# A change to a kernel

A Trainium2 kernel in raw Bass. Each change is traced through the code before it is run; then its result is given, and at the end why.

## The inputs

From the reference program:

~~~python
D_MODEL = 1024
BATCH = 1
SEQ = 1024
DEPTH = 1
DEC_BATCH = 8
DEC_SEQ = 16
PAST_LEN = 512
CHUNK = 64
Q_BLOCK = 128
EPS = 1e-6
D_FF = 2816
MLA_HEADS = 8
Q_LORA = 384
KV_LORA = 256
NOPE_DIM = 64
ROPE_DIM = 32
MLA_V_DIM = 64
ROPE_THETA = 10000.0
FOX_HEADS = 8
FOX_HEAD_DIM = 64
FOX_W = FOX_HEADS * FOX_HEAD_DIM
MIX_W = MLA_HEADS * MLA_V_DIM + FOX_W
IN_COLS = Q_LORA + KV_LORA + ROPE_DIM + 3 * FOX_W + FOX_HEADS
kernel_name = "mla_fox_macaron_streaming_step"
_drawn_inputs = setup_inputs
def setup_inputs(seed: int = 0) -> dict:
    key = jax.random.key(seed)
    ks = jax.random.split(key, 32)
    f32 = jnp.float32
    def nrm(k, shape, scale=1.0):
        return jax.random.normal(k, shape, f32) * scale
    def gain(k, n):
        return 1.0 + 0.02 * jax.random.normal(k, (DEPTH, n), f32)
    return {
        "x_prompt": nrm(ks[0], (BATCH, SEQ, D_MODEL)),
        "x_sample": nrm(ks[1], (DEC_BATCH, DEC_SEQ, D_MODEL)),
        "cache_mla_ckv": nrm(ks[2], (DEPTH, DEC_BATCH, PAST_LEN, KV_LORA)),
        "cache_mla_krope": nrm(ks[3], (DEPTH, DEC_BATCH, PAST_LEN, ROPE_DIM)),
        "cache_fox_k": nrm(ks[4], (DEPTH, DEC_BATCH, PAST_LEN, FOX_HEADS, FOX_HEAD_DIM)),
        "cache_fox_v": nrm(ks[5], (DEPTH, DEC_BATCH, PAST_LEN, FOX_HEADS, FOX_HEAD_DIM)),
        "cache_fox_logf": jax.nn.log_sigmoid(3.0 + nrm(ks[6], (DEPTH, DEC_BATCH, PAST_LEN, FOX_HEADS))),
        "g_ffn1_pre": gain(ks[7], D_MODEL),
        "g_ffn1_post": gain(ks[8], D_MODEL),
        "w_ffn1_gu": nrm(ks[9], (DEPTH, D_MODEL, 2 * D_FF), D_MODEL ** -0.5),
        "w_ffn1_down": nrm(ks[10], (DEPTH, D_FF, D_MODEL), D_FF ** -0.5),
        "g_mix_pre": gain(ks[11], D_MODEL),
        "g_mix_post": gain(ks[12], D_MODEL),
        "w_in": nrm(ks[13], (DEPTH, D_MODEL, IN_COLS), D_MODEL ** -0.5),
        "b_forget": 3.0 + 0.1 * nrm(ks[14], (DEPTH, FOX_HEADS)),
        "g_q_latent": gain(ks[15], Q_LORA),
        "w_q_up": nrm(ks[16], (DEPTH, Q_LORA, MLA_HEADS * (NOPE_DIM + ROPE_DIM)), Q_LORA ** -0.5),
        "g_kv_latent": gain(ks[17], KV_LORA),
        "w_kv_up": nrm(ks[18], (DEPTH, KV_LORA, MLA_HEADS * (NOPE_DIM + MLA_V_DIM)), KV_LORA ** -0.5),
        "w_out": nrm(ks[19], (DEPTH, MIX_W, D_MODEL), MIX_W ** -0.5),
        "g_ffn2_pre": gain(ks[20], D_MODEL),
        "g_ffn2_post": gain(ks[21], D_MODEL),
        "w_ffn2_gu": nrm(ks[22], (DEPTH, D_MODEL, 2 * D_FF), D_MODEL ** -0.5),
        "w_ffn2_down": nrm(ks[23], (DEPTH, D_FF, D_MODEL), D_FF ** -0.5),
    }
def setup_inputs(seed=0):
    import zlib
    import numpy as np
    out = dict(_drawn_inputs(seed))
    spreads = {}
    factors = {'g_ffn1_pre': 3.283,
     'g_ffn1_post': 4.945,
     'g_mix_post': 11.92,
     'g_q_latent': 8.0,
     'g_kv_latent': 3.02,
     'g_ffn2_pre': 21.505,
     'g_ffn2_post': 34.792,
     'cache_fox_logf': 4.089}
    for name, (base, spread) in spreads.items():
        noise = np.random.default_rng([zlib.crc32(name.encode()), seed]).standard_normal(out[name].shape)
        drawn = base * np.exp(spread * noise) if base else spread * noise
        out[name] = __import__('jax').numpy.asarray(drawn.astype(out[name].dtype))
    for name, factor in factors.items():
        out[name] = (out[name] * factor).astype(out[name].dtype)
    return out
~~~

## The kernel

This version passes the check below. Parts that the changes do not touch are left out, as marked.

~~~python
import numpy as np
import concourse.bass as bass
from concourse import mybir
from contextlib import ExitStack
F32, F32R, BF16 = mybir.dt.float32, mybir.dt.float32r, mybir.dt.bfloat16
ACT, ALU, AX = mybir.ActivationFunctionType, mybir.AluOpType, mybir.AxisListType
P = 128
D = 1024
KD = D // P
SEQ, DECB, DECT, PAST = 1024, 8, 16, 512
T = SEQ + DECB * DECT
TT = T // P
PT = SEQ // P
# ... lines 14 to 19 left out
HALF = 512
class Tools:
# ... lines 22 to 33 left out
    def sb(self, name, shape, dt=F32):
        return self.ctx.enter_context(self.nc.sbuf_tensor(f"{self.tag}_{name}", shape, dt))
    def ps(self, name, shape, dt=F32):
        return self.ctx.enter_context(self.nc.psum_tensor(f"{self.tag}_{name}", shape, dt))
    def sem(self, name):
        self.sems.append(self.ctx.enter_context(self.nc.semaphore(f"{self.tag}_{name}")))
        return self.sems[-1]
# ... lines 41 to 57 left out
class Boundary:
    def __init__(self, k, name, acc, acc_ready, ident, xT_hi, xT_lo, post, pre, buffers, flips):
        self.acc, self.acc_ready, self.ident, self.xT_hi, self.xT_lo = acc, acc_ready, ident, xT_hi, xT_lo
        self.post, self.pre, self.flips = post, pre, flips
# ... lines 62 to 81 left out
    def load_and_store(self, sp, end=TT, start=0):
# ... lines 83 to 107 left out
    def dve(self, dve, s):
# ... lines 109 to 122 left out
        for m, t in self.stages(s):
# ... lines 124 to 128 left out
            dst = self.normed_rows[t % 2] if m else self.acc[:, t, :]
# ... lines 130 to 148 left out
def feed_forward(nc, tag, ident, acc, xT_hi, xT_lo, w_gu, w_down, gu_raw, gu_in, rows_of, entry_pre, exit_post, exit_pre, load_next):
    with Tools(nc, tag) as k:
# ... lines 151 to 198 left out
        with k.block() as block:
# ... lines 200 to 273 left out
            def _(dve):
# ... lines 275 to 283 left out
                def down(i, t, first=False):
                    for h in range(2):
                        m = 2 * t + h
                        dst = acc[:, t, h * HALF:h * HALF + HALF]
# ... lines 288 to 357 left out
QL, KVL, ROPE, NOPE, VD = 384, 256, 32, 64, 64
H = 8
FW = H * 64
QW = NOPE + ROPE
# ... lines 362 to 364 left out
QC, KC = QL // P, KVL // P
KH = KD // 2
def load_in_group(sp, raw, w_in, columns, loaded):
    src = w_in.rearrange("(k p) n -> p k n", p=P)
# ... lines 369 to 373 left out
def input_projection(nc, tag, w_in, raw, raw_at, first_in, xT_hi, xT_lo, fox_rows, cq, ckv, gate):
# ... lines 375 to 378 left out
    with Tools(nc, tag) as k:
# ... lines 380 to 393 left out
        with k.block() as block:
# ... lines 395 to 421 left out
            def _(dve):
# ... lines 423 to 426 left out
                for n in range(NG):
                    for t in range(TT):
# ... lines 429 to 436 left out
                        else:
                            dve.tensor_copy(ckv[:, t, :], prod[:, t % R, 0:KVL + ROPE]).then_inc(taken, 1)
# ... lines 439 to 457 left out
def latents(nc, tag, ident, cq, ckv, gate, g_q, g_kv, b_forget, w_q_up, w_kv_up, cos_sin, q_rows, kv_rows, region, krope, logf, ckv_out, krope_out, logf_out):
    R = 3
    HQ = H * QW // 2
    with Tools(nc, tag) as k:
# ... lines 462 to 473 left out
        flip = k.ps("flip", [P, 4, HALF])
# ... lines 475 to 482 left out
        both = ((cq, QL, cqT_hi, cqT_lo, QC), (ckv, KVL, ckvT_hi, ckvT_lo, KC))
        def made_by(t):
            return 2 * (t + 1) + 2 * min(t + 1, PT)
        with k.block() as block:
            @block.sync
            def _(sp):
# ... lines 489 to 497 left out
                sp.dma_start(ckv_out.rearrange("(t p) n -> p t n", p=P), ckv[:, :, 0:KVL]).then_inc(stored, 16)
# ... lines 499 to 506 left out
            def _(act):
                def evacuate(t):
                    for h in range(2):
                        n = made_by(t - 1) + h
                        act.wait_ge(made, n + 1)
                        act.activation(q_rows[:, t, h * HQ:h * HQ + HQ], prod[:, n % 4, 0:HQ], ACT.Copy).then_inc(taken, 1)
                    for h in range(2 if t < PT else 0):
                        n = made_by(t - 1) + 2 + h
                        act.wait_ge(made, n + 1)
                        act.activation(kv_rows[:, t, h * HALF:h * HALF + HALF], prod[:, n % 4, :], ACT.Copy).then_inc(taken, 1)
                def split_high(t):
                    for m, (_, _, hi, _, pieces) in enumerate(both):
# ... lines 519 to 521 left out
                        act.activation(hi[:, t % R, :, :], flip[:, (2 * t + m) % 4, 0:pieces * P].rearrange("p (k n) -> p k n", n=P), ACT.Copy).then_inc(hi_ok, 1)
                for t in range(TT + 2):
                    if t < TT:
                        if t:
                            act.wait_ge(squared, 2 * t)
                        for m, (rows, w, _, _, _) in enumerate(both):
                            act.activation(junk[:, m * QL:m * QL + w], rows[:, t, 0:w], ACT.Square, accum_out=ssq[:, t, m:m + 1]).then_inc(squared, 1)
                        act.wait_ge(mean_ok, 2 * t + 2)
                        act.activation(root[:, t, :], mean[:, t, :], ACT.Sqrt).then_inc(root_ok, 1)
                    for n, (raw, hi) in enumerate(((q_raw, q_hi), (kv_raw, kv_hi))):
                        if t == n:
                            act.wait_ge(w_at[n], 16)
                            act.activation(hi[:, :, :], raw[:, :, :], ACT.Copy).then_inc(w_hi, 1)
# ... lines 535 to 541 left out
                act.activation(e[:, :, :], mag[:, :, :], ACT.Exp, scale=-1.0).then_inc(exped, 1)
                act.wait_ge(exped, 1)
                act.activation(lnp[:, :, :], e[:, :, :], ACT.Ln, bias=1.0).then_inc(lned, 1)
            @block.vector
            def _(dve):
# ... lines 547 to 565 left out
                for t in range(TT + 2):
                    if t < TT:
# ... lines 568 to 575 left out
                        for m, (rows, w, _, _, _) in enumerate(both):
                            gain = (gq_bc, gkv_bc)[m]
                            dve.scalar_tensor_tensor(rows[:, t, 0:w], rows[:, t, 0:w], rstd[:, t, m:m + 1], gain[:, :], ALU.mult, ALU.mult).then_inc(normed, 1)
# ... lines 579 to 583 left out
                    if t == 2:
# ... lines 585 to 590 left out
                        dve.tensor_tensor(krope[:, :, 0:ROPE // 2], rot_k[:, :, 0, :], rot_k[:, :, 1, :], ALU.subtract).then_inc(key_roped, 1)
                        dve.tensor_tensor(krope[:, :, ROPE // 2:ROPE], rot_k[:, :, 2, :], rot_k[:, :, 3, :], ALU.add).then_inc(key_roped, 1)
# ... lines 593 to 631 left out
KROWS = NM + PT
# ... lines 633 to 643 left out
def prompt_attention(nc, tag, ident, ident_bf, mask_bf, kdim, scale, loaded, load_count, stage_head, stage_ops, v_of, o_rows, o_at):
    with Tools(nc, tag) as k:
# ... lines 646 to 652 left out
        nmax = [k.sb(f"nmax{b}", [P, PT, PT]) for b in range(2)]
# ... lines 654 to 657 left out
        scores = k.ps("scores", [P, 2, HALF])
# ... lines 659 to 668 left out
        max_ok = k.sem("max_ok")
        rows_ready = k.sem("rows_ready")
        s_ready = k.sem("s_ready")
        exp_ok = k.sem("exp_ok")
        pv_ok = k.sem("pv_ok")
        inverse_ok = k.sem("inverse_ok")
        o_taken = k.sem("o_taken")
# ... lines 676 to 680 left out
        with k.block() as block:
            @block.gpsimd
            def _(pool):
                for b in range(2):
                    pool.memset(nmax[b][:, :, :], 0.0).then_inc(cleared, 1)
# ... lines 686 to 688 left out
                with pool.Fori(0, PAIRS) as i:
                    for b in range(2):
                        pool.wait_ge(prepared, i * (2 * PREP) + (b + 1) * PREP)
                        stage_head(pool, i * 2 + b, q_st[b], k_st[b], staged)
                        pool.wait_ge(pv_ok, i * (2 * NCH) + (b + 1) * NCH)
                        pool.tensor_copy(v_st[b][:, :, 0:VD], v_of(i * 2 + b)).then_inc(v_staged, 1)
            @block.scalar
            def _(act):
                def exponent(n, b, s):
                    _, _, c0 = CHUNKS[s]
                    w = HALF - c0 % HALF
                    act.wait_ge(s_ready, n * NCH + (s + 1))
                    act.activation(probs[:, s % 2, 0:w], scores[:, s % 2, 0:w], ACT.Exp).then_inc(exp_ok, 1)
                def preparation(n, b, step):
                    for r in PREP_AT.get(step, ()):
                        _, hi, _ = prep_parts(b, r)
                        act.wait_ge(prepared, n * PREP + (2 * PREP + r + 1))
                        act.activation(hi, turn[0:kdim, r % 2, :], ACT.Copy, scale=scale if r % 2 == 0 else 1.0).then_inc(prep_hi, 1)
                    if step in ROWS_AT:
                        g = ROWS_AT[step]
                        act.wait_ge(rows_ready, n * HALVES + (g + 1))
                        act.activation(qT_hi[b][NM:KROWS, g * HALF:g * HALF + HALF], turn[0:PT, g % 2, :], ACT.Copy).then_inc(maxima_hi, 1)
# ... lines 711 to 729 left out
            def _(dve):
                def preparation(n, b, step):
                    for r in PREP_AT.get(step, ()):
                        _, hi, lo = prep_parts(b, r)
                        dve.wait_ge(prep_hi, n * PREP + (r + 1))
                        dve.scalar_tensor_tensor(lo, turn[0:kdim, r % 2, :], scale if r % 2 == 0 else 1.0, plain(hi), ALU.mult, ALU.subtract).then_inc(turn_out[r % 2], 1)
                    for t in MAX_AT.get(step, ()):
                        at = t % 2 * HALF if t < HT else 0
                        dve.wait_ge(rough_ready, n * PT + (t + 1))
                        dve.tensor_reduce(nmax[b][:, t, t:t + 1], rough[:, at:at + (t + 1) * P], axis=AX.X, op=ALU.max, negate=True).then_inc(max_ok, 1)
                    if step in ROWS_AT:
# ... lines 741 to 743 left out
                        dve.tensor_tensor(qT_lo[b][NM:KROWS, cols], turn[0:PT, g % 2, :], plain(qT_hi[b][NM:KROWS, cols]), ALU.subtract).then_inc(turn_out[g % 2], 1)
                def normalise(n, b, h):
                    dve.wait_ge(pv_ok, n * NCH + (2 * NCH + LAST_OF_HALF[h] + 1))
                    dve.reciprocal(inverse[:, b, h, :].unsqueeze(2), out[:, h, :, VD:VD + 1]).then_inc(inverse_ok, 1)
                    dve.wait_ge(inverse_ok, n * HALVES + (h + 1))
                    dve.tensor_tensor(o_rows[:, h * HT:h * HT + HT, bass.ds(n * VD + o_at, VD)], out[:, h, :, 0:VD],
                                      inverse[:, b, h, :].unsqueeze(2).broadcast_to([P, HT, VD]), ALU.mult).then_inc(o_taken, 1)
# ... lines 751 to 757 left out
                def clear(b):
                    for x in (qT_hi, qT_lo, kT_lo, kT_hi):
                        rows = slice(kdim // 32 * 32, KROWS)
                        if x is not kT_hi:
                            dve.memset(plain(x[b][rows, :]), 0.0).then_inc(rows_cleared, 1)
# ... lines 763 to 778 left out
            def _(pe):
                pe.sem_inc(prepared, 2 * PREP)
                pe.sem_inc(exp_ok, 2)
                pe.sem_inc(pv_ok, 2 * NCH)
                for free in (*turn_out, max_ok):
                    pe.sem_inc(free, 1)
                pe.sem_inc(o_taken, HALVES)
                def preparation(n, b, step):
# ... lines 787 to 794 left out
                    for t in MAX_AT.get(step, ()):
# ... lines 796 to 798 left out
                        pe.wait_ge(max_ok, n * PT + (1 + (0 if t < 2 else t - 1 if t < HT else t)))
# ... lines 800 to 808 left out
                    if step in ROWS_AT:
                        g = ROWS_AT[step]
                        pe.wait_ge(turn_out[g % 2], n * PASS + PASS)
                        pe.wait_ge(max_ok, n * PT + (1 + (g + 1) * HT))
# ... lines 813 to 815 left out
                def score(n, b, s):
                    h, t, c0 = CHUNKS[s]
                    w = (h + 1) * HALF - c0
                    if s == 0 or h != CHUNKS[s - 1][0]:
                        pe.wait_ge(turn_out[h % 2], n * PASS + (1 + PASS))
                    pe.wait_ge(exp_ok, n * NCH + (s + 1))
                    diagonal = c0 == t * P
                    last = split_product(pe, scores[:, s % 2, 0:w], kT_hi[b][:, t * P:t * P + P], kT_lo[b][:, t * P:t * P + P],
                                         qT_hi[b][:, c0:c0 + w], qT_lo[b][:, c0:c0 + w], True, not diagonal)
                    if diagonal:
                        last = pe.matmul(scores[:, s % 2, 0:P], mask_bf, ident_bf[:, :], start=False, stop=True)
                    last.then_inc(s_ready, 1)
                def head(n, b, follows):
                    for s, (h, t, c0) in enumerate(CHUNKS):
# ... lines 830 to 835 left out
                        pe.wait_ge(exp_ok, n * NCH + (2 + s + 1))
                        if t == 0:
                            pe.wait_ge(o_taken, n * HALVES + (h + 1))
# ... lines 839 to 842 left out
                        last.then_inc(pv_ok, 1)
# ... lines 844 to 854 left out
def mla_prompt(nc, ident, ident_bf, mask_bf, q_rows, kv_rows, krope, o_rows):
    def stage(pool, n, q_st, k_st, done):
        pool.tensor_copy(q_st[:, :, :], q_rows[:, 0:PT, bass.ds(n * QW, QW)]).then_inc(done, 1)
        pool.tensor_copy(k_st[:, :, 0:NOPE], kv_rows[:, :, bass.ds(n * (NOPE + VD), NOPE)]).then_inc(done, 1)
        pool.tensor_copy(k_st[:, :, NOPE:QW], krope[:, 0:PT, :]).then_inc(done, 1)
# ... lines 860 to 862 left out
def load_fox_rows(sp, fox_rows, rows, loaded):
    for n in range(3):
        sp.dma_start(rows[n][:, :, :], fox_rows[n, 0:SEQ, :].rearrange("(t p) n -> p t n", p=P)).then_inc(loaded, 16)
def fox_prompt(nc, ident, ident_bf, mask_bf, tri, ones, logf, rows, loaded, o_rows):
    scale = 64 ** -0.5
    with Tools(nc, "decay") as k:
        q_decay = k.sb("q_decay", [P, PT, H, 2])
        k_decay = k.sb("k_decay", [P, PT, H, 2])
        with Tools(nc, "cumsum") as c:
# ... lines 872 to 876 left out
            before = c.sb("before", [P, PT, H])
            summed, step = c.sem("summed"), c.sem("step")
            with k.block() as block:
# ... lines 880 to 885 left out
                def _(dve):
# ... lines 887 to 891 left out
                    dve.wait_ge(step, PT)
                    dve.tensor_tensor(cum[:, :, :], within[:, :, :], before[:, :, :], ALU.add).then_inc(step, 1)
                    dve.wait_ge(step, PT + 1)
                    dve.tensor_copy(cum_hi[:, :, :], cum[:, :, :]).then_inc(step, 1)
                    dve.wait_ge(step, PT + 2)
                    dve.tensor_tensor(cum_lo[:, :, :], cum[:, :, :], plain(cum_hi[:, :, :]), ALU.subtract).then_inc(step, 1)
                    dve.wait_ge(step, PT + 3)
# ... lines 899 to 901 left out
        def stage(pool, n, q_st, k_st, done):
            pool.tensor_copy(q_st[:, :, 0:64], rows[0][:, :, bass.ds(n * 64, 64)]).then_inc(done, 1)
            pool.tensor_copy(q_st[:, :, 64:66].unsqueeze(2), q_decay[:, :, bass.ds(n, 1), :]).then_inc(done, 1)
            pool.memset(q_st[:, :, 66:68], 1 / scale).then_inc(done, 1)
            pool.tensor_copy(k_st[:, :, 0:64], rows[1][:, :, bass.ds(n * 64, 64)]).then_inc(done, 1)
            pool.memset(k_st[:, :, 64:66], 1.0).then_inc(done, 1)
            pool.tensor_copy(k_st[:, :, 66:68].unsqueeze(2), k_decay[:, :, bass.ds(n, 1), :]).then_inc(done, 1)
# ... lines 909 to 911 left out
NEW = DECT
CK = PAST // P
KEYS = PAST + NEW
BH = DECB * H
assert BH == 64 and H * NEW == P and PAST % 64 == 0 and NEW <= 64
def sample_setup(nc, ident, q_sample, w_kv_up, select, cache_logf, fox_rows, ckv_out, krope_out, logf_out, s):
    with Tools(nc, "setup") as k:
# ... lines 919 to 924 left out
        fq, fk, cn, kn = k.sb("fq", [P, FW]), k.sb("fk", [P, FW]), k.sb("cn", [P, KVL]), k.sb("kn", [P, ROPE])
        qnT = k.sb("qnT", [NOPE, H, P])
        wkT = k.sb("wkT", [NOPE, H, KVL])
        flip = k.ps("flip", [P, 4, HALF])
        rows_in, regrouped, sel_at, flipped, moved, ready, scanned, absorbed = [k.sem(n) for n in ("rows_in", "regrouped", "sel_at", "flipped", "moved", "ready", "scanned", "absorbed")]
        sel_low, sel_high = s["aug_l"][0:BH, :, :], s["aug_l"][BH:P, :, :]
        with k.block() as block:
            @block.sync
            def _(sp):
                sp.dma_start(logs_in[:, :, :, :], cache_logf.rearrange("b (p r) h -> p b r h", r=CK)).then_inc(rows_in, 16)
                tail = slice(SEQ, T)
                sp.dma_start(fq[:, :], fox_rows[0, tail, :]).then_inc(rows_in, 16)
                sp.dma_start(fk[:, :], fox_rows[1, tail, :]).then_inc(rows_in, 16)
                sp.dma_start(cn[:, :], ckv_out[tail, :]).then_inc(rows_in, 16)
                sp.dma_start(kn[:, :], krope_out[tail, :]).then_inc(rows_in, 16)
                sp.dma_start(s["w_kv"][:, :, :], w_kv_up.rearrange("(k p) n -> p k n", p=P)).then_inc(rows_in, 16)
                sp.dma_start(new_logs[:, :, :], logf_out[tail, :].rearrange("(b t) h -> t b h", t=NEW)).then_inc(rows_in, 16)
# ... lines 942 to 949 left out
            def _(pe):
# ... lines 951 to 955 left out
                for n, rows in ((1, fq), (2, fk)):
                    for c in range(4):
                        last = pe.transpose(flip[:, n, c * P:c * P + P], rows[:, c * P:c * P + P], ident[:, :])
                    last.then_inc(flipped, 1)
                for c in range(KC):
                    pe.transpose(flip[:, 3, c * P:c * P + P], cn[:, c * P:c * P + P], ident[:, :])
                pe.transpose(flip[0:ROPE, 3, KVL:KVL + P], kn[:, :], ident[:, :])
                pe.transpose(flip[0:BH, 3, KVL + P:KVL + P + NEW], new_logs[:, :, :].rearrange("t b h -> t (b h)"), ident[0:NEW, 0:NEW]).then_inc(flipped, 1)
                heads = q_sample[:, :].rearrange("p (h n) -> p h n", n=QW)
                for n in range(4, 8):
                    pe.wait_ge(moved, n - 3)
                    for c in range(4):
                        h = (n % 2) * 4 + c
                        if n < 6:
                            last = pe.transpose(flip[0:NOPE, n % 4, c * P:c * P + P], heads[:, h, 0:NOPE], ident[:, :])
                        else:
                            last = pe.transpose(flip[0:ROPE, n % 4, c * P:c * P + P], heads[:, h, NOPE:QW], ident[:, :])
                    last.then_inc(flipped, 1)
                for n in range(8, 12):
                    pe.wait_ge(moved, n - 3)
                    for c in range(4):
                        h = (n - 8) * 2 + c // 2
                        last = pe.transpose(flip[0:NOPE, n % 4, c * P:c * P + P], s["w_kv"][:, c % 2, h * P:h * P + NOPE], ident[:, :])
                    last.then_inc(flipped, 1)
                for n in range(12, 16):
                    pe.wait_ge(moved, 12 if n == 12 else n - 3)
                    c = (n - 12) // 2
                    for i in range(4):
                        h = n % 2 * 4 + i
                        last = pe.matmul(flip[:, n % 4, i * P:i * P + P], wkT[:, h, c * P:c * P + P], qnT[:, h, :], start=True, stop=True)
                    last.then_inc(flipped, 1)
            @block.vector
            def _(dve):
                dve.wait_ge(rows_in, 112)
                dve.tensor_copy(logs_r[:, :, :, :].rearrange("p r b h -> p b r h"), logs_in[:, :, :, :]).then_inc(regrouped, 1)
                dve.wait_ge(flipped, 1)
                dve.tensor_copy(logs[:, 0:PAST].rearrange("q (p r) -> q r p", r=CK), flip[0:BH, 0, :].rearrange("q (r p) -> q r p", r=CK)).then_inc(moved, 1)
                dve.wait_ge(flipped, 2)
                dve.wait_ge(ready, 1)
                for j in range(2):
                    for c in range(4):
                        src = flip[64 * j:64 * j + 64, 1, c * P:c * P + P].rearrange("p (b t) -> p b t", t=NEW)
                        last = dve.tensor_scalar(s["qbd"][64 * j:64 * j + 64, c, :, (2 * c + j) * NEW:(2 * c + j + 1) * NEW], src, 64 ** -0.5, None, ALU.mult)
                last.then_inc(moved, 1)
                dve.wait_ge(flipped, 3)
                dve.tensor_copy(s["knT"][:, :, :], flip[:, 2, :].rearrange("p (c n) -> p c n", c=4)).then_inc(moved, 1)
                dve.wait_ge(flipped, 4)
                dve.tensor_copy(s["cnT"][:, :, :], flip[:, 3, 0:KVL].rearrange("p (c n) -> p c n", c=KC))
                dve.tensor_copy(s["krnT"][:, :], flip[0:ROPE, 3, KVL:KVL + P])
                dve.tensor_copy(logs[:, PAST:KEYS], flip[0:BH, 3, KVL + P:KVL + P + NEW]).then_inc(moved, 1)
                for n in range(4, 8):
                    dve.wait_ge(flipped, n + 1)
                    hs = slice(n % 2 * 4, n % 2 * 4 + 4)
                    if n < 6:
                        dve.tensor_copy(qnT[:, hs, :], flip[0:NOPE, n % 4, :].rearrange("p (h n) -> p h n", h=4)).then_inc(moved, 1)
                    else:
                        dve.tensor_copy(s["qrT"][:, :, hs, :].rearrange("p b h t -> p h b t"), flip[0:ROPE, n % 4, :].rearrange("p (h b t) -> p h b t", h=4, t=NEW)).then_inc(moved, 1)
                for n in range(8, 12):
                    dve.wait_ge(flipped, n + 1)
                    dve.tensor_copy(wkT[:, (n - 8) * 2:(n - 8) * 2 + 2, :], flip[0:NOPE, n % 4, :].rearrange("p (h n) -> p h n", h=2)).then_inc(moved, 1)
                for n in range(12, 16):
                    dve.wait_ge(flipped, n + 1)
                    c, hs = (n - 12) // 2, slice(n % 2 * 4, n % 2 * 4 + 4)
                    dve.tensor_copy(s["qcT"][:, c, :, hs, :].rearrange("p b h t -> p h b t"), flip[:, n % 4, :].rearrange("p (h b t) -> p h b t", h=4, t=NEW)).then_inc(moved, 1)
                dve.wait_ge(ready, 2)
                dve.wait_ge(moved, 16)
                dve.tensor_tensor_scan(cum[:, :], ones[:, :], logs[:, :], 0.0, ALU.mult, ALU.add).then_inc(scanned, 1)
                dve.wait_ge(scanned, 1)
                dve.tensor_scalar(s["aug_r"][0:BH, :], cum[:, :], -1.0, None, ALU.mult)
                dve.memset(s["aug_r"][BH:P, :], 1.0)
                dve.tensor_copy(s["l_new"][BH:P, :], cum[:, PAST:KEYS]).then_inc(scanned, 1)
                dve.wait_ge(scanned, 2)
                dve.wait_ge(sel_at, 32)
                grid = sel_high.rearrange("q b (h t) -> q (b h) t", t=NEW)
# ... lines 1030 to 1044 stand in the diff
        qa = [k.sb(f"qa{b}", [P, P]) for b in range(2)]
        p_sb = [k.sb(f"p_sb{m}", [P, KEYS]) for m in range(2)]
        pT = [k.sb(f"pT{m}", [P, CK, P]) for m in range(2)]
        pTn = [k.sb(f"pTn{m}", [NEW, P]) for m in range(2)]
        nmax, total, inverse = [k.sb(n, [P, 2, 2]) for n in ("nmax", "total", "inverse")]
        picked = k.sb("picked", [P, H, 64])
        folded = k.sb("folded", [P, 64])
# ... lines 1052 to 1074 stand in the diff
            @block.sync
# ... lines 1076 to 1087 stand in the diff
                    for b in range(2):
                        n = i * 2 + b
                        pool.wait_ge(s_ready, i * 4 + (2 * b + 2))
                        pool.tensor_copy(qc[b][:, :, :].unsqueeze(2), s["qcT"][:, :, bass.ds(n, 1), :, :].rearrange("p c b h t -> p c b (h t)")).then_inc(staged, 1)
                        pool.tensor_copy(qr[b][:, :].unsqueeze(1), s["qrT"][:, bass.ds(n, 1), :, :].rearrange("p b h t -> p b (h t)")).then_inc(staged, 1)
# ... lines 1093 to 1120 stand in the diff
                for b in range(2):
# ... lines 1122 to 1141 stand in the diff
                    dve.wait_ge(folded_ok, n + 1)
                    dve.tensor_tensor(picked[:, :, :], o_ps[:, :].rearrange("p (h d) -> p h d", h=H), head_pick.unsqueeze(2).broadcast_to([P, H, 64]), ALU.mult).then_inc(o_taken, 1)
                    dve.wait_ge(o_taken, n2 + (1 + 2))
# ... lines 1145 to 1151 stand in the diff
                for b in range(2):
# ... lines 1153 to 1202 stand in the diff
                for b in range(2):
                    stream(DECB // 2 - 1, b, b == 0)
        with Tools(nc, "back") as e:
            olT = fk[0][:, :, :].rearrange("p r n -> p (r n)").rearrange("p (c h b t) -> p c h b t", c=KC, h=H, t=NEW)
# ... lines 1207 to 1213 stand in the diff
                def _(sp):
                    load_fox_rows(sp, fox_rows, prompt_rows, prompt_loaded)
                @block.tensor
                def _(pe):
                    for n, (b, m) in enumerate(units):
                        if n >= 2:
                            pe.wait_ge(hopped, n - 1)
                        if m == 0:
                            for c in range(KC):
                                last = pe.transpose(banks[m][:, c * P:c * P + P], o_mla[:, b, c * P:c * P + P], ident[:, :])
                        else:
                            last = pe.transpose(banks[m][0:64, 0:P], o_fox[:, b, :], ident[:, :])
                        last.then_inc(hop, 1)
                    pe.wait_ge(hopped, len(units))
                    for h in range(H):
                        for c in range(KC):
                            pe.matmul(mla_out[:, h * VD:h * VD + VD], olT[:, c, h, :, :].rearrange("p b t -> p (b t)"), s["w_kv"][:, c, h * P + NOPE:h * P + P],
                                      start=(c == 0), stop=(c == KC - 1))
                    for h in range(H):
                        last = pe.transpose(fox_out[:, h * 64:h * 64 + 64], ofT[:, h, :, :].rearrange("p b t -> p (b t)"), ident[0:64, 0:64])
                    last.then_inc(hop, 1)
                @block.vector
                def _(dve):
                    for n, (b, m) in enumerate(units):
                        dve.wait_ge(hop, n + 1)
                        if m == 0:
                            dve.tensor_copy(olT[:, :, :, b, :], banks[m][:, 0:KVL].rearrange("p (c h t) -> p c h t", c=KC, t=NEW)).then_inc(hopped, 1)
# ... lines 1241 to 1248 stand in the diff
        hi = k.sb("hi", [P, KD, D], F32R)
        lo = k.sb("lo", [P, KD, D], F32R)
        raw_at = nc.sbuf_base
        raw = k.sb("raw", [P, RAW, D])
        more_at = nc.sbuf_base
        k.sb("more", [P, 4, D])
        prod = k.ps("prod", [P, 2, HALF])
        flip = k.ps("flip", [P, 2, HALF])
        leave_flip = k.ps("leave_flip", [P, 4, HALF])
        w_at = [k.sem(f"w_at{s}") for s in range(RAW)]
        w_lo = [k.sem(f"w_lo_{n}") for n in ("pool", "dve")]
        w_hi, flipped, hi_ok, lo_ok, made, taken = [k.sem(n) for n in ("w_hi", "flipped", "hi_ok", "lo_ok", "made", "taken")]
        src = w_out.rearrange("(k p) n -> p k n", p=P)
        AFTER = 3
        def row_made(act, t):
            act.wait_ge(taken, 2 * t + 2)
        leave = Boundary(k, "exit", acc, row_made, ident, xT_hi, xT_lo, post, pre,
                         [Region(nc, tag, at, 2 * D * 4) for at in (more_at, more_at + 2 * D * 4, raw_at, raw_at + 2 * D * 4)],
                         [leave_flip[:, n, :] for n in range(4)])
        def split_weight(eng, c):
            eng.wait_ge(w_hi, c + 1)
            eng.tensor_tensor(lo[:, c, :], raw[:, c % RAW, :], plain(hi[:, c, :]), ALU.subtract).then_inc(w_lo[c % 2], 1)
        with k.block() as block:
            @block.sync
            def _(sp):
                for c in range(KD):
                    if c >= RAW:
                        sp.wait_ge(w_lo[c % 2], (c - RAW) // 2 + 1)
                    sp.dma_start(raw[:, c % RAW, :], src[:, c, :]).then_inc(w_at[c % RAW], 16)
                leave.load_first(sp)
                leave.load_and_store(sp, TT - 2)
                sp.wait_ge(made, 2 * TT)
                load_next(sp)
                leave.load_and_store(sp, TT, TT - 2)
            @block.scalar
            def _(act):
                def split_high(t):
                    for h in range(2):
                        act.wait_ge(flipped, 2 * t + h + 1)
                        act.activation(xT_hi[:, 4 * h:4 * h + 4, t * P:t * P + P], flip[:, h, :].rearrange("p (k n) -> p k n", k=4),
                                       ACT.Copy).then_inc(hi_ok, 1)
                split_high(0)
                for c in range(KD):
                    act.wait_ge(w_at[c % RAW], 16 * (c // RAW + 1))
                    act.activation(hi[:, c, :], raw[:, c % RAW, :], ACT.Copy).then_inc(w_hi, 1)
# ... lines 1294 to 1305 left out
            def _(dve):
                def split_low(t):
                    for h in range(2):
                        dve.wait_ge(hi_ok, 2 * t + h + 1)
                        dve.tensor_tensor(xT_lo[:, 4 * h:4 * h + 4, t * P:t * P + P], flip[:, h, :].rearrange("p (k n) -> p k n", k=4),
# ... lines 1311 to 1350 left out
def layer(nc, x_prompt, x_sample, cache_ckv, cache_krope, cache_fk, cache_fv, cache_logf, g1_pre, g1_post, w1_gu, w1_down,
# ... lines 1352 to 1359 left out
    with Tools(nc, "all") as k:
        ident = k.sb("ident", [P, P])
        ident_bf = k.sb("ident_bf", [P, P], BF16)
        mask_bf = k.sb("mask_bf", [P, 2 * P + NEW], BF16)
# ... lines 1364 to 1399 left out
        with Tools(nc, "mix") as m:
            fox_loaded = m.sem("fox_loaded")
            logf, krope = m.sb("logf", [P, TT, H]), m.sb("krope", [P, TT, ROPE])
            with Tools(nc, "lat") as l:
                cq, ckv, gate = l.sb("cq", [P, TT, QL]), l.sb("ckv", [P, TT, KVL + ROPE]), l.sb("gate", [P, TT, H])
# ... lines 1405 to 1410 left out
            with Tools(nc, "dec_all") as d:
# ... lines 1412 to 1416 left out
                free = spare("dec_x")
# ... lines 1418 to 1428 left out
def kernel(**inputs):
# ... lines 1430 to 1462 left out
    y, ckv, krope, fox, logf = (r[f"out_{n}"] for n in outs)
    results = [y[:SEQ].reshape(1, SEQ, D), y[SEQ:].reshape(DECB, DECT, D)]
    for rows, lead in ((slice(0, SEQ), (1, 1, SEQ)), (slice(SEQ, T), (1, DECB, DECT))):
# ... lines 1466 to 1468 left out
~~~

## The check

Each version is built for the chip and then run in the instruction-level simulator with its race detector on. The run must end, and the outputs must be finite and agree with the reference within bounds. A version can fail by a data race, a semaphore race, a deadlock, NaN or inf, wrong values, a read of memory that it has not written, or a refusal by the build. The simulator fills memory that was never written with NaN and refuses most reads of bytes that still belong to an earlier tile. The race detector takes semaphore waits and drains, with what follows from them, as order. Queue order serves between TensorE's matmuls and transposes, except in the row-tile case below; on another engine it does not order a compute instruction's write after an earlier compute instruction's read, whatever the distance. It also counts as data races, when nothing orders them, two engines on one PSUM bank and 32-partition quadrant, reads included; two matmuls from different row tiles of one tiling mode into one bank and quadrant; and two Pool instructions in which different Q7 cores both read or both write the same 16 partitions, the cores being counted from each operand's start partition. A wait on an engine's compute instruction covers its earlier compute instructions. Most reads of SBUF or PSUM bytes last written under another tensor's name are refused, padding included.

## Change 1, to the kernel above

~~~diff
--- before.py
+++ after.py
@@ -1030,15 +1030,16 @@
                 dve.tensor_tensor(grid, grid, s["l_new"][BH:P, :].unsqueeze(1).broadcast_to([BH, BH, NEW]), ALU.mult)
 def sample_attention(nc, ident, ident_bf, mask_bf, head_pick, s, cache_ckv, cache_krope, cache_fk, cache_fv, fox_rows, ckv_out, o_rows, prompt_rows, prompt_loaded):
     with Tools(nc, "dec") as k:
+        ckv_in = [k.sb(f"ckv_in{b}", [P, CK, KVL]) for b in range(2)]
         ckv = [k.sb(f"ckv{b}", [P, CK, KVL]) for b in range(2)]
         kr = [k.sb(f"kr{b}", [P, CK, ROPE]) for b in range(2)]
         fk = [k.sb(f"fk{b}", [P, CK, FW]) for b in range(2)]
         fv = [s["fv0"], s["fv1"]]
         cn = [k.sb(f"cn{b}", [NEW, KVL]) for b in range(2)]
         vn = [k.sb(f"vn{b}", [NEW, FW]) for b in range(2)]
-        ckvT = [k.sb(f"ckvT{b}", [P, KC, PAST]) for b in range(2)]
-        krT = [k.sb(f"krT{b}", [ROPE, PAST]) for b in range(2)]
-        fkT = [k.sb(f"fkT{b}", [P, 4, PAST]) for b in range(2)]
+        ckvT = k.sb("ckvT", [P, KC, PAST])
+        krT = k.sb("krT", [ROPE, PAST])
+        fkT = k.sb("fkT", [P, 4, PAST])
         qc = [k.sb(f"qc{b}", [P, KC, P]) for b in range(2)]
         qr = [k.sb(f"qr{b}", [ROPE, P]) for b in range(2)]
         qf = [k.sb(f"qf{b}", [P, 4, P]) for b in range(2)]
@@ -1052,23 +1053,32 @@
         o_mla = k.sb("o_mla", [P, DECB, KVL])
         o_fox = k.sb("o_fox", [P, DECB, 64])
         flip = k.ps("flip", [P, 2, HALF])
-        scores = [k.ps(f"scores{m}", [P, 2 * HALF]) for m in range(2)]
-        pT_ps = k.ps("pT_ps", [P, HALF])
+        scores = k.ps("scores", [P, 3 * HALF])
+        mla_at, fox_at = 0, 3 * HALF - KEYS
+        pT_ps = k.ps("pT_ps", [P, 2, HALF])
         o_ps = k.ps("o_ps", [P, HALF])
-        cache_in = [k.sem(f"cache_in{b}") for b in range(2)]
+        span = [scores[:, mla_at:mla_at + KEYS], scores[:, fox_at:fox_at + KEYS]]
+        cached_part = [span[0][:, 0:PAST], span[1][:, NEW:KEYS]]
+        new_part = [span[0][:, PAST:KEYS], span[1][:, 0:NEW]]
+        p_cached = [p_sb[0][:, 0:PAST], p_sb[1][:, NEW:KEYS]]
+        p_new = [p_sb[0][:, PAST:KEYS], p_sb[1][:, 0:NEW]]
+        pTn_ps = [scores[0:NEW, HALF + (m + 1) * P:HALF + (m + 2) * P] for m in range(2)]
+        keys_in = [k.sem(f"keys_in{b}") for b in range(2)]
+        values_in = [k.sem(f"values_in{b}") for b in range(2)]
         staged = k.sem("staged")
+        kept = k.sem("kept")
         flip_ready = k.sem("flip_ready")
         flip_ok = [k.sem("flip_ok_act"), k.sem("flip_ok_dve")]
         s_ready = k.sem("s_ready")
-        max_ok, exp_ok, pt_ready, pt_ok = [k.sem(n) for n in ("max_ok", "exp_ok", "pt_ready", "pt_ok")]
+        raw_max, max_ok, exp_ok, pt_ready, pt_ok = [k.sem(n) for n in ("raw_max", "max_ok", "exp_ok", "pt_ready", "pt_ok")]
         pv_ok = k.sem("pv_ok")
         inverse_ok, picked_ok, folded_ok, o_taken = [k.sem(n) for n in ("inverse_ok", "picked_ok", "folded_ok", "o_taken")]
-        LOADS, STAGES, FLIPS = 6, 4, 7
-        def flips(b):
-            out = [([ckv[b][:, r, c * P:c * P + P] for r in range(CK)], ckvT[b][:, c, :], P) for c in range(KC)]
-            out += [([kr[b][:, r, :] for r in range(CK)], krT[b][:, :], ROPE)]
-            out += [([fk[b][:, r, c * P:c * P + P] for r in range(CK)], fkT[b][:, c, :], P) for c in range(4)]
-            return out
+        LOADS, STAGES, FLIPS = 3, 4, 7
+        flips = [([P, c, "ckv"], ckvT[:, c, :]) for c in range(KC)] + [([ROPE, 0, "kr"], krT[:, :])] + [([P, c, "fk"], fkT[:, c, :]) for c in range(4)]
+        def flip_rows(b, g, r):
+            (_, c, what), _ = flips[g]
+            source = {"ckv": ckv_in, "kr": kr, "fk": fk}[what][b]
+            return source[:, r, :] if what == "kr" else source[:, r, c * P:c * P + P]
         def flip_number(b, g):
             return b * FLIPS + g
         with k.block() as block:
@@ -1076,12 +1086,18 @@
             def _(sp):
                 with sp.Fori(0, DECB // 2) as i:
                     for b in range(2):
+                        def cache_of(src):
+                            return src[bass.ds(i * 2 + b, 1), :, :].rearrange("b (p r) n -> p (b r) n", r=CK)
+                        sp.wait_ge(flip_ready, i * (2 * FLIPS) + (b + 1) * FLIPS)
+                        sp.dma_start(kr[b][:, :, :], cache_of(cache_krope)).then_inc(keys_in[b], 16)
+                        sp.dma_start(fk[b][:, :, :], cache_of(cache_fk)).then_inc(keys_in[b], 16)
+                        sp.wait_ge(kept, i * 2 + (b + 1))
+                        sp.dma_start(ckv_in[b][:, :, :], cache_of(cache_ckv)).then_inc(keys_in[b], 16)
                         sp.wait_ge(pv_ok, i * 4 + (2 * b + 2))
-                        for dst, src in ((ckv, cache_ckv), (kr, cache_krope), (fk, cache_fk), (fv, cache_fv)):
-                            sp.dma_start(dst[b][:, :, :], src[bass.ds(i * 2 + b, 1), :, :].rearrange("b (p r) n -> p (b r) n", r=CK)).then_inc(cache_in[b], 16)
+                        sp.dma_start(fv[b][:, :, :], cache_of(cache_fv)).then_inc(values_in[b], 16)
                         new = bass.ds((i * 2 + b) * NEW + SEQ, NEW)
-                        sp.dma_start(cn[b][:, :], ckv_out[new, :]).then_inc(cache_in[b], 16)
-                        sp.dma_start(vn[b][:, :], fox_rows[2, new, :]).then_inc(cache_in[b], 16)
+                        sp.dma_start(cn[b][:, :], ckv_out[new, :]).then_inc(values_in[b], 16)
+                        sp.dma_start(vn[b][:, :], fox_rows[2, new, :]).then_inc(values_in[b], 16)
             @block.gpsimd
             def _(pool):
                 with pool.Fori(0, DECB // 2) as i:
@@ -1093,28 +1109,41 @@
                         pool.tensor_copy(qf[b][:, :, :].unsqueeze(2), s["qbd"][:, :, bass.ds(n, 1), :]).then_inc(staged, 1)
                         pool.tensor_copy(qa[b][:, :].unsqueeze(1), s["aug_l"][:, bass.ds(n, 1), :]).then_inc(staged, 1)
             def take_flips(eng, copy, parity, i2, b):
-                for g, (_, dst, parts) in enumerate(flips(b)):
+                for g, ((parts, _, _), dst) in enumerate(flips):
                     G = flip_number(b, g)
                     if G % 2 == parity:
-                        eng.wait_ge(flip_ready, i2 * (2 * FLIPS) + (G + 1))
+                        eng.wait_ge(flip_ready, i2 * (2 * FLIPS) + (2 * FLIPS + G + 1))
                         copy(dst, flip[0:parts, parity, :]).then_inc(flip_ok[parity], 1)
             @block.scalar
             def _(act):
                 def copy(dst, src):
                     return act.activation(dst, src, ACT.Copy)
+                def keep(i2, b):
+                    act.wait_ge(keys_in[b], i2 * (16 * LOADS) + 16 * LOADS)
+                    act.wait_ge(pv_ok, i2 * 4 + (2 * b + 2))
+                    copy(ckv[b][:, :, :], ckv_in[b][:, :, :]).then_inc(kept, 1)
+                def exponents(i2, b):
+                    act.wait_ge(max_ok, i2 * 4 + (2 * b + 2))
+                    for m in range(2):
+                        act.activation(p_sb[m][:, :], span[m], ACT.Exp, bias=nmax[:, b, m:m + 1],
+                                       scale=QW ** -0.5 if m == 0 else 1.0, accum_out=total[:, b, m:m + 1]).then_inc(exp_ok, 1)
                 def stream(i, b, follows):
-                    n2 = i * 4 + 2 * b
-                    for m in range(2):
-                        act.wait_ge(max_ok, n2 + (m + 1))
-                        act.activation(p_sb[m][:, :], scores[m][:, 0:KEYS], ACT.Exp, bias=nmax[:, b, m:m + 1],
-                                       scale=QW ** -0.5 if m == 0 else 1.0, accum_out=total[:, b, m:m + 1]).then_inc(exp_ok, 1)
                     if follows:
                         take_flips(act, copy, 0, i + b, 1 - b)
-                    for m in range(2):
-                        act.wait_ge(pt_ready, n2 + (m + 1))
-                        act.activation(pT[m][:, :, :], pT_ps[:, :].rearrange("p (r n) -> p r n", r=CK), ACT.Copy)
-                        act.activation(pTn[m][:, :], scores[m][0:NEW, HALF + P:HALF + 2 * P], ACT.Copy).then_inc(pt_ok, 1)
+                    def cached(m):
+                        return copy(pT[m][:, :, :], pT_ps[:, m, :].rearrange("p (r n) -> p r n", r=CK))
+                    act.wait_ge(pt_ready, i * 4 + (2 * b + 1))
+                    cached(0)
+                    act.wait_ge(pt_ready, i * 4 + (2 * b + 2))
+                    copy(pTn[0][:, :], pTn_ps[0])
+                    copy(pTn[1][:, :], pTn_ps[1]).then_inc(pt_ok, 1)
+                    cached(1).then_inc(pt_ok, 1)
+                    if follows:
+                        keep(i + b, 1 - b)
+                        exponents(i + b, 1 - b)
                 take_flips(act, copy, 0, 0, 0)
+                keep(0, 0)
+                exponents(0, 0)
                 with act.Fori(0, DECB // 2 - 1) as i:
                     for b in range(2):
                         stream(i, b, True)
@@ -1122,20 +1151,18 @@
                     stream(DECB // 2 - 1, b, b == 0)
             @block.vector
             def _(dve):
-                def stream(i, b, follows):
-                    n2 = i * 4 + 2 * b
-                    n = i * 2 + b
+                def maxima(i2, b):
                     for m in range(2):
-                        dve.wait_ge(s_ready, n2 + (4 + m + 1))
-                        dve.tensor_reduce(nmax[:, b, m:m + 1], scores[m][:, 0:KEYS], axis=AX.X, op=ALU.max, negate=True).then_inc(max_ok if m else inverse_ok, 1)
+                        dve.wait_ge(s_ready, i2 * 4 + (4 + 2 * b + m + 1))
+                        dve.tensor_reduce(nmax[:, b, m:m + 1], span[m], axis=AX.X, op=ALU.max, negate=True).then_inc(max_ok if m else raw_max, 1)
                         if m == 0:
-                            dve.wait_ge(inverse_ok, n * 2 + 1)
+                            dve.wait_ge(raw_max, i2 * 2 + (b + 1))
                             dve.tensor_scalar(nmax[:, b, 0:1], nmax[:, b, 0:1], QW ** -0.5, None, ALU.mult).then_inc(max_ok, 1)
-                    if follows:
-                        take_flips(dve, dve.tensor_copy, 1, i + b, 1 - b)
+                def outputs(i, b):
+                    n, n2 = i * 2 + b, i * 4 + 2 * b
                     dve.wait_ge(exp_ok, n2 + 2)
                     dve.reciprocal(inverse[:, b, :], total[:, b, :]).then_inc(inverse_ok, 1)
-                    dve.wait_ge(inverse_ok, n * 2 + 2)
+                    dve.wait_ge(inverse_ok, n + 1)
                     dve.wait_ge(pv_ok, n2 + (4 + 1))
                     dve.tensor_scalar(o_mla[:, bass.ds(n, 1), :], o_ps[:, 0:KVL].unsqueeze(1), inverse[:, b, 0:1], None, ALU.mult).then_inc(o_taken, 1)
                     dve.wait_ge(pv_ok, n2 + (4 + 2))
@@ -1145,7 +1172,13 @@
                     dve.tensor_reduce(folded[:, :], picked[:, :, :].rearrange("p h d -> p d h"), axis=AX.X, op=ALU.add).then_inc(picked_ok, 1)
                     dve.wait_ge(picked_ok, n + 1)
                     dve.tensor_scalar(o_fox[:, bass.ds(n, 1), :], folded[:, :].unsqueeze(1), inverse[:, b, 1:2], None, ALU.mult).then_inc(folded_ok, 1)
+                def stream(i, b, follows):
+                    if follows:
+                        take_flips(dve, dve.tensor_copy, 1, i + b, 1 - b)
+                        maxima(i + b, 1 - b)
+                    outputs(i, b)
                 take_flips(dve, dve.tensor_copy, 1, 0, 0)
+                maxima(0, 0)
                 with dve.Fori(0, DECB // 2 - 1) as i:
                     for b in range(2):
                         stream(i, b, True)
@@ -1153,50 +1186,64 @@
                     stream(DECB // 2 - 1, b, b == 0)
             @block.tensor
             def _(pe):
+                pe.sem_inc(flip_ready, 2 * FLIPS)
+                pe.sem_inc(kept, 2)
                 pe.sem_inc(s_ready, 4)
                 pe.sem_inc(pv_ok, 4)
-                for free in (pt_ok, o_taken, folded_ok):
+                for free in (o_taken, folded_ok):
                     pe.sem_inc(free, 1)
-                def transpose_caches(i2, b):
-                    pe.wait_ge(cache_in[b], i2 * (16 * LOADS) + 16 * LOADS)
-                    for g, (rows, _, parts) in enumerate(flips(b)):
+                def transpose_keys(i2, b):
+                    pe.wait_ge(keys_in[b], i2 * (16 * LOADS) + 16 * LOADS)
+                    for g, ((parts, _, _), _) in enumerate(flips):
                         G = flip_number(b, g)
-                        if not isinstance(i2, int) or G // 2:
+                        if not isinstance(i2, int) or G // 2 or i2:
                             pe.wait_ge(flip_ok[G % 2], i2 * FLIPS + G // 2)
                         for r in range(CK):
-                            last = pe.transpose(flip[0:parts, G % 2, r * P:r * P + P], rows[r], ident[:, :])
+                            last = pe.transpose(flip[0:parts, G % 2, r * P:r * P + P], flip_rows(b, g, r), ident[:, :])
                         last.then_inc(flip_ready, 1)
                 def product(out, pairs, more):
                     for c, (w, x) in enumerate(pairs):
                         last = pe.matmul(out, w, x, start=(c == 0), stop=(c == len(pairs) - 1 and not more))
                     return last
-                def stream(i, b, follows):
-                    n, n2 = i * 2 + b, i * 4 + 2 * b
+                def score(i2, b, last_stream=None):
+                    n = i2 * 2 + b
                     new = bass.ds(n * NEW, NEW)
                     pe.wait_ge(staged, n * STAGES + STAGES)
                     for e in range(2):
-                        pe.wait_ge(flip_ok[e], i * FLIPS + ((FLIPS + 1 - e) // 2 if b == 0 else FLIPS))
-                    pe.wait_ge(pt_ok, n2 + 1)
-                    product(scores[0][:, 0:PAST], [(qc[b][:, c, :], ckvT[b][:, c, :]) for c in range(KC)] + [(qr[b][:, :], krT[b][:, :])], False)
-                    product(scores[0][:, PAST:KEYS], [(qc[b][:, c, :], s["cnT"][:, c, new]) for c in range(KC)] + [(qr[b][:, :], s["krnT"][:, new])], False).then_inc(s_ready, 1)
-                    product(scores[1][:, 0:PAST], [(qf[b][:, c, :], fkT[b][:, c, :]) for c in range(4)] + [(qa[b][:, :], s["aug_r"][:, 0:PAST].rearrange("q (p r) -> q r p", r=CK))], False)
-                    product(scores[1][:, PAST:KEYS], [(qf[b][:, c, :], s["knT"][:, c, new]) for c in range(4)] + [(qa[b][:, :], s["aug_r"][:, PAST:KEYS])], True)
-                    pe.matmul(scores[1][:, PAST:KEYS], ident_bf[:, :], mask_bf, start=False, stop=True).then_inc(s_ready, 1)
+                        pe.wait_ge(flip_ok[e], i2 * FLIPS + ((FLIPS + 1 - e) // 2 if b == 0 else FLIPS))
+                    product(cached_part[0], [(qc[b][:, c, :], ckvT[:, c, :]) for c in range(KC)] + [(qr[b][:, :], krT[:, :])], False)
+                    if last_stream is not None:
+                        pe.wait_ge(pt_ok, last_stream + 1)
+                    product(new_part[1], [(qf[b][:, c, :], s["knT"][:, c, new]) for c in range(4)] + [(qa[b][:, :], s["aug_r"][:, PAST:KEYS])], True)
+                    pe.matmul(new_part[1], ident_bf[:, :], mask_bf, start=False, stop=True)
+                    product(new_part[0], [(qc[b][:, c, :], s["cnT"][:, c, new]) for c in range(KC)] + [(qr[b][:, :], s["krnT"][:, new])], False).then_inc(s_ready, 1)
+                    product(cached_part[1], [(qf[b][:, c, :], fkT[:, c, :]) for c in range(4)] + [(qa[b][:, :], s["aug_r"][:, 0:PAST].rearrange("q (p r) -> q r p", r=CK))], False).then_inc(s_ready, 1)
+                def stream(i, b, follows):
+                    n2 = i * 4 + 2 * b
                     if follows:
-                        transpose_caches(i + b, 1 - b)
+                        transpose_keys(i + b, 1 - b)
                     for m in range(2):
                         pe.wait_ge(exp_ok, n2 + (m + 1))
-                        pe.wait_ge(pt_ok, n2 + (1 + m))
                         for r in range(CK):
-                            pe.transpose(pT_ps[:, r * P:r * P + P], p_sb[m][:, r * P:r * P + P], ident[:, :])
-                        pe.transpose(scores[m][0:NEW, HALF + P:HALF + 2 * P], p_sb[m][:, PAST:KEYS], ident[:, :]).then_inc(pt_ready, 1)
-                        pe.wait_ge(pt_ok, n2 + (1 + m + 1))
-                        pe.wait_ge(o_taken, n2 + (1 + m))
+                            last = pe.transpose(pT_ps[:, m, r * P:r * P + P], p_cached[m][:, r * P:r * P + P], ident[:, :])
+                        if m == 0:
+                            last.then_inc(pt_ready, 1)
+                    for m in range(2):
+                        last = pe.transpose(pTn_ps[m], p_new[m], ident[:, :])
+                    last.then_inc(pt_ready, 1)
+                    if follows:
+                        score(i + b, 1 - b, n2)
+                    pe.wait_ge(values_in[b], i * (16 * LOADS) + 16 * LOADS)
+                    pe.wait_ge(kept, i * 2 + (b + 3))
+                    for m in range(2):
+                        pe.wait_ge(pt_ok, n2 + (m + 1))
+                        pe.wait_ge(o_taken, n2 + (m + 1))
                         rows, new_rows, w = (ckv[b], cn[b], KVL) if m == 0 else (fv[b], vn[b], FW)
                         for r in range(CK):
                             pe.matmul(o_ps[:, 0:w], pT[m][:, r, :], rows[:, r, :], start=(r == 0), stop=False)
                         pe.matmul(o_ps[:, 0:w], pTn[m][:, :], new_rows[:, :], start=False, stop=True).then_inc(pv_ok, 1)
-                transpose_caches(0, 0)
+                transpose_keys(0, 0)
+                score(0, 0)
                 with pe.Fori(0, DECB // 2 - 1) as i:
                     for b in range(2):
                         stream(i, b, True)
@@ -1207,7 +1254,7 @@
             ofT = fk[1][0:64, :, :].rearrange("p r n -> p (r n)")[:, 0:H * P].rearrange("p (h b t) -> p h b t", h=H, t=NEW)
             hop, hopped, rows_ok = e.sem("hop"), e.sem("hopped"), e.sem("rows_ok")
             banks = [flip[:, 0, :], flip[:, 1, :]]
-            mla_out, fox_out = pT_ps, o_ps
+            mla_out, fox_out = pT_ps[:, 0, :], o_ps[:, :]
             units = [(b, m) for b in range(DECB) for m in range(2)]
             with e.block() as block:
                 @block.sync
@@ -1241,8 +1288,8 @@
                         else:
                             dve.tensor_copy(ofT[:, :, b, :], banks[m][0:64, 0:P].rearrange("p (h t) -> p h t", t=NEW)).then_inc(hopped, 1)
                     dve.wait_ge(hop, len(units) + 1)
-                    dve.tensor_copy(o_rows[:, PT, 0:HALF], mla_out[:, :])
-                    dve.tensor_copy(o_rows[:, PT, HALF:D], fox_out[:, :])
+                    dve.tensor_copy(o_rows[:, PT, 0:HALF], mla_out)
+                    dve.tensor_copy(o_rows[:, PT, HALF:D], fox_out)
 def output_projection(nc, tag, ident, w_out, xT_hi, xT_lo, acc, post, pre, load_next):
     RAW = 4
     with Tools(nc, tag) as k:
~~~

### Trace

1. Hunks in order.
- SBUF: adds `ckv_in` x2; `ckvT`, `krT`, `fkT` become single.
- PSUM: `scores` becomes one tensor of 3 banks, `pT_ps` takes 2, and span/part views and `pTn_ps` are cut from them.
- Semaphores: `cache_in` splits into `keys_in` and `values_in`; `kept` and `raw_max` are new. LOADS is 3.
- SP: key loads, latent load and value loads get separate waits.
- `take_flips`: threshold raised by 14.
- ACT: new `keep` and `exponents`; `stream` reordered.
- DVE: `maxima` for the following unit comes before `outputs`.
- PE: new initial increments, `score` split out, and `pt_ok` loses its bias.
- Back phase: `mla_out`, `fox_out` become APs.

2. Space. SBUF gains 2·4·256·4 = 8192 bytes. It loses 4096 (`ckvT`), 2048 (`krT`) and 8192 (`fkT`), so the net is -6144. PSUM was flip 2 + scores 4 + pT 1 + o 1 = 8 banks, and is now 2+3+2+1 = 8. Both fit where the old version fitted.

3. Bank geometry. `fox_at` = 1536-528 = 1008. Span 0 is columns 0:528: cached 0:512 in bank 0, new 512:528 in bank 1. Span 1 is 1008:1536: new 1008:1024 in bank 1, cached 1024:1536 in bank 2. `pTn_ps` is 640:768 and 768:896 in bank 1. No matmul output crosses a bank and no ranges overlap.

4. Does a `start=True` in bank 1 spoil an open group? The order is `new_part[1]`, its mask matmul with `stop=True`, then `new_part[0]`. The PSUM page of the Trainium skill says the first matmul's flag clears bits, not data, over the bank. The fox group is already complete when the mla group starts, so its numbers stay. `p_sb[1]` inherits new-first order; `p_cached[1]` is 16:528 and `p_new[1]` is 0:16, matching `fv` and `vn` respectively. The cached columns keep r-major order, matching `aug_r` rearranged "q r p".

5. SP against readers, unit v = 2i+b. `flip_ready` starts at 14, and the wait is 7v+7 = 14+7(v-1), so transposes of v-2 are done: `kr`, `fk`, `ckv_in` are free of PE reads. `kept` starts at 2, and the wait v+1 means keep(v-2) is done, so ACT no longer reads `ckv_in[b]`. `pv_ok` starts at 4, and 2v+2 means outputs of v-2 are done, freeing `fv`, `cn`, `vn`. At v=0 the waits are 7, 1, 2, all met by initial increments; at v=2 they are 21, 3, 6; at v=7 they are 56, 8, 16.

6. Can later DMAs fill an earlier `keys_in` wait? Each unit adds 48. `kr` of v+2 is issued only after `flip_ready` shows v transposed, which followed PE's wait for the full 48(i+1). So the value had been reached already when ACT's keep(v) asks for it. `values_in` likewise is reused only after pv(v). No partial count can pass.

7. Two engines increment `kept`: PE's `sem_inc(kept, 2)` and ACT. ACT's keep first waits `pv_ok` >= 2, and PE raises `pv_ok` after `kept`. The initial two therefore always come first.

8. Flips. `take_flips` waits 14·i2+14+G+1; the first is 15, the last 14·3+14+13+1 = 70, the final value. PE waits `flip_ok[G%2]` >= 7·i2+G//2, the exact number of earlier flips of that parity; G=0,1 of i2=0 are skipped on empty banks. `score` waits 4 and 3 at b=0, and 7 and 7 at b=1: correct counts of G 0..6 and 0..13.

9. `ckvT` is single now: could unit 1's copy overwrite it while score(0) reads? PE issues `score(0, 0)` before `transpose_keys` of unit 1. The copy waits for a transpose of unit 1, and TensorE matmuls complete in program order by the skill's TensorE page. The writer engine alternates with b, but score(0)'s `flip_ok` waits lie between the two writes.

10. Score banks. Before score(u+1), PE has waited `exp_ok` 2u+1 and 2u+2, so ACT has read both spans, and ACT's exponents waited for both maxima. Bank 1 is also read by ACT's `pTn` copies; `pe.wait_ge(pt_ok, last_stream + 1)` stands before `new_part[1]`, and the first `pt_ok` increment is on `pTn[1]`'s copy. Since n2=0 is tested with `is not None`, unit 0 is covered too. The earlier write goes to bank 0 only. `pTn_ps` is written after `exp_ok` 2u+2, so it never meets the exponent's reads.

11. DVE max 0 reads banks 0 and 1 on the first `s_ready`. The remaining PE product writes bank 2 only. Max 1 reads banks 1 and 2 after the second. ACT waits `max_ok` 2v+2, so ACT and DVE do not share bank 1.

12. `pT_ps`: ACT reads bank m=0 after `pt_ready` 2u+1 while PE fills bank m=1, and bank 1 after 2u+2. Writes for u+1 follow PE's `pt_ok` waits 2u+1 and 2u+2. `pT` and `pTn` are rewritten only after u+1's `pt_ready`, behind pv(u) on PE. `p_sb` is rewritten after `pt_ready` 2u+2, which covers both last transposes.

13. `keep`: it writes `ckv[b]` for v after `pv_ok` 2v+2, so pv(v-2) has finished. PE's `kept` wait u+3 = 2+(u+1) demands keep(u) exactly. `ckv_in` to `ckv` is the same shape and float32, legal on ScalarE.

14. Small statistics. `nmax[b]` for u+2 is written after DVE waited `exp_ok` of u. `total[b]` is rewritten by ACT after `max_ok` of u+2, which stands behind DVE's reciprocal of u. `inverse[b]`: reciprocal(u+2) must follow the reads of u; outputs(u+1) waits `folded_ok` >= u+2, initial 1 plus u+1 completions, which covers `o_fox` of u and the earlier `o_mla`. `raw_max` adds one per unit with wait v+1; `inverse_ok` likewise with n+1. The same-engine rewrite of `nmax` has the `raw_max` wait.

15. Staging: `s_ready` 2v+2 with initial 4 means score(v-2) is done. Its second increment is on the fox product, after the last reads of `qc`, `qr`, `qf`, `qa`.

16. Is there a cycle? PE in stream u: transposes (keys from SP), exp(u) (made in ACT's previous stream), pTn, score(u+1) needing ACT's pTn copies, pv(u) needing `o_taken` of u-1. ACT: flips(u+1), pt(u), keep(u+1) needing pv(u-1), exponents(u+1) needing score(u+1). DVE: flips(u+1), maxima(u+1), outputs(u). SP before keys(u+1) needs only pv(u-2), flips(u-1), kept(u-1). Every need points to something issued earlier. The last unit runs with `follows` false, so no score 8 is awaited.

17. Back phase. `pT_ps[:, 0, :]` and `o_ps[:, :]` are [P, 512] and slice as before. Placement of `prompt_rows` relative to the shifted `fk`, `o_mla` and `o_fox` is in lines left out; nothing printed shows an overlap.

18. Weighing. Counts, banks, layouts and orders all close. The riskiest access is `new_part[1]` in bank 1, shared with the `pTn` copies; `pe.wait_ge(pt_ok, last_stream + 1)` closes it. The next riskiest is the single `ckvT`, closed by `take_flips` waiting on a transpose behind the score. The remaining doubt is the hidden region placement. The forecast is a pass.

Verdict before the run: it passes the check (chance of passing: 87 in 100).

### Result

The version passed the check.

## Why change 1 passed

A near version failed with a data race:

~~~text
PsumBankConflict: PSUM bank conflict (core 0): DVE READ(dec_scores) and the earlier Activation READ(dec_scores) both use PSUM bank 3, partitions 0-31, and nothing orders them: the earlier instruction is Activation instruction #499 and engine DVE is only synchronized with Activation instructions through #497.
Prior Instruction I-6454 : ACT Activation wait:S[dec_max_ok]>=1 out=[dt.float32@dec_p_sb0_set:[[528, 128], [1, 528]], dt.float32@dec_total_set:[[4, 128], [1, 1]]] in=[dt.float32@dec_scores_set:[[1536, 128], [1, 528]], dt.float32@dec_nmax_set:[[4, 128], [1, 1]], 0.10206207261596575, 0] func=ActivationFunctionType.Exp  update:S[dec_exp_ok]++1
[cut]
~~~

From that version to this one:

~~~diff
--- before.py
+++ after.py
@@ -1124,6 +1124,6 @@
                     copy(ckv[b][:, :, :], ckv_in[b][:, :, :]).then_inc(kept, 1)
                 def exponents(i2, b):
+                    act.wait_ge(max_ok, i2 * 4 + (2 * b + 2))
                     for m in range(2):
-                        act.wait_ge(max_ok, i2 * 4 + (2 * b + m + 1))
                         act.activation(p_sb[m][:, :], span[m], ACT.Exp, bias=nmax[:, b, m:m + 1],
                                        scale=QW ** -0.5 if m == 0 else 1.0, accum_out=total[:, b, m:m + 1]).then_inc(exp_ok, 1)
~~~

The weak place is the middle bank of `scores`. `span[0]` covers columns 0:528 and `span[1]` covers 1008:1536, so both reach into columns 512:1024: `new_part[0]` at 512:528 and `new_part[1]` at 1008:1024.

DVE's second `tensor_reduce` over `span[1]` must therefore not run beside ACT's first `Exp` over `span[0]`, although they share no bytes. In `exponents`, `act.wait_ge(max_ok, i2 * 4 + (2 * b + 2))` stands before the loop, so both maxima are finished before either exponent reads. The next maxima wait for `s_ready`, which follows PE's waits on both `exp_ok` counts.

The near version waited `2 * b + m + 1` inside the loop. Its message shows the ACT `Exp` with `wait:S[dec_max_ok]>=1`, reading 528 columns of `dec_scores`, against an unordered DVE read in PSUM bank 3. The DVE instruction is not printed; it is likely the `span[1]` maximum. Bank 3 fits the middle bank if `flip` takes the first two.

The deciding rule is in the check's text and the message. The PSUM page of the Trainium skill agrees: two engines on one bank and quadrant collide, reads against reads included.

The trace in hindsight. The forecast was right. Step 11 decided it: it places both spans in bank 1 of `scores` and closes the overlap with ACT's wait for `max_ok` 2v+2, the very line that the near version lacked. Step 18 ranked `new_part[1]` against the `pTn` copies as the riskiest access; the failure seen nearby was the one of step 11.

Recounted: net SBUF -6144 bytes, 8 PSUM banks, `flip_ready` ending at 70, SP's waits of 56, 8 and 16 at v=7, and `kept` at u+3.

Step 17 rested on left-out lines for the placement of `prompt_rows`. The pass settles that doubt under the simulator only; a chip was not run.

To carry over. When separate PSUM tensors are packed into one so that two spans share a bank, list every engine pair that reads or writes that bank and find the wait between them, reads against reads included, even where the columns are disjoint.
